# A change to a kernel

A Trainium2 kernel in raw Bass. Each change is traced through the code before it is run; then its result is given, and at the end why.

## The inputs

From the reference program:

~~~python
D_MODEL = 1024
BATCH = 1
SEQ = 2048
DEPTH = 1
HEAD_DIM = 64
D_DIFF = D_MODEL // 2
D_DIL = D_MODEL - D_DIFF
DIFF_V_DIM = 2 * HEAD_DIM
N_HEADS_DIFF = D_DIFF // DIFF_V_DIM
N_HEADS_DIL = D_DIL // HEAD_DIM
D_MIX = D_DIFF + D_DIL
D_IN = 3 * D_DIFF + 3 * D_DIL
DIL_PATTERNS = ((128, 1), (512, 4), (2048, 16))
DIL_BLOCK = 64
Q_BLOCK = 128
D_FF = 4 * D_MODEL
D_PLE = 256
ROPE_THETA = 10000.0
NORM_EPS = 1e-6
SUBLN_EPS = 1e-5
NEG_INF = -1e30
kernel_name = "hybrid_diffattn_dilated_encoder_layer"
_drawn_inputs = setup_inputs
def setup_inputs(seed: int = 0) -> dict:
    key = jax.random.key(seed)
    ks = jax.random.split(key, 20)
    f32 = jnp.float32
    nrm = lambda k, shape, s: jax.random.normal(k, shape, f32) * s
    gain = lambda k, shape: 1.0 + 0.05 * jax.random.normal(k, shape, f32)
    return {
        "x": jax.random.normal(ks[0], (BATCH, SEQ, D_MODEL), f32),
        "p": jax.random.normal(ks[1], (DEPTH, BATCH, SEQ, D_PLE), f32),
        "w_in": nrm(ks[2], (DEPTH, D_MODEL, D_IN), D_MODEL ** -0.5),
        "w_out": nrm(ks[3], (DEPTH, D_MIX, D_MODEL), D_MIX ** -0.5),
        "g_mix": gain(ks[4], (DEPTH, D_MODEL)),
        "lambda_q1": nrm(ks[5], (DEPTH, HEAD_DIM), 0.1),
        "lambda_k1": nrm(ks[6], (DEPTH, HEAD_DIM), 0.1),
        "lambda_q2": nrm(ks[7], (DEPTH, HEAD_DIM), 0.1),
        "lambda_k2": nrm(ks[8], (DEPTH, HEAD_DIM), 0.1),
        "g_subln": gain(ks[9], (DEPTH, DIFF_V_DIM)),
        "g_mlp": gain(ks[10], (DEPTH, D_MODEL)),
        "w_up": nrm(ks[11], (DEPTH, D_MODEL, D_FF), D_MODEL ** -0.5),
        "w_down": nrm(ks[12], (DEPTH, D_FF, D_MODEL), 0.5 * D_FF ** -0.5),
        "g_ple": gain(ks[13], (DEPTH, D_MODEL)),
        "w_ple_gate": nrm(ks[14], (DEPTH, D_MODEL, D_MODEL), D_MODEL ** -0.5),
        "w_ple_proj": nrm(ks[15], (DEPTH, D_PLE, D_MODEL), D_PLE ** -0.5),
        "g_final": gain(ks[16], (D_MODEL,)),
    }
def setup_inputs(seed=0):
    import zlib
    import numpy as np
    out = dict(_drawn_inputs(seed))
    spreads = {}
    factors = {'lambda_q1': 8.0, 'lambda_k2': 3.149, 'g_ple': 7.338}
    for name, (base, spread) in spreads.items():
        noise = np.random.default_rng([zlib.crc32(name.encode()), seed]).standard_normal(out[name].shape)
        drawn = base * np.exp(spread * noise) if base else spread * noise
        out[name] = __import__('jax').numpy.asarray(drawn.astype(out[name].dtype))
    for name, factor in factors.items():
        out[name] = (out[name] * factor).astype(out[name].dtype)
    return out
~~~

## The kernel

This version passes the check below. Parts that the changes do not touch are left out, as marked.

~~~python
from collections import namedtuple
from contextlib import ExitStack
import numpy as np
import concourse.bass as bass
from concourse import mybir
P = 128
SEQ = 2048
DM = 1024
TILES = SEQ // P
PAIRS = TILES // 2
KC = DM // P
HD = 64
GROUP = 512
MAPS = GROUP // HD
# ... lines 15 to 18 left out
SCALE = HD ** -0.5
NEG = -1e30
PATTERNS = ((128, 1), (512, 4), (2048, 16))
RADIUS = 64
# ... lines 23 to 48 left out
class Fixed:
    def __init__(self, kit):
# ... lines 51 to 53 left out
        self.lam_in = sb("lam_in", [P, 4, HD])
        self.lam_prod = sb("lam_prod", [P, 2, HD])
# ... lines 56 to 58 left out
        self.gain_in = sb("gain_in", [P, 2 * HD])
        self.gain = sb("gain", [P, 2 * HD])
# ... lines 61 to 81 left out
def project_phase(kit, block, fixed):
    nc, D = kit.nc, kit.dram
# ... lines 84 to 90 left out
    BLOCKS = SEQ // GROUP
# ... lines 92 to 94 left out
    with ExitStack() as mem:
# ... lines 96 to 99 left out
        rot = sb("rot", [P, 2, SEQ])
# ... lines 101 to 104 left out
        xt_hi = sb("xt_hi", [P, KC, SEQ], F32R)
        xt_lo = sb("xt_lo", [P, KC, SEQ], F32R)
# ... lines 107 to 150 left out
        def split_views(w, n, k):
# ... lines 152 to 154 left out
            return (by_half(w, n)[:, :, 4 * k:4 * k + 4].rearrange("p h c (m d) -> p (c m) h d", d=HD // 2),
                    raw.rearrange("p c (m h d) -> p (c m) h d", h=2, d=HD // 2))
# ... lines 157 to 160 left out
        def store_v(sp, n, t):
# ... lines 162 to 164 left out
            sp.dma_start(D[("vd", "vg")[kind]][t * P:(t + 1) * P, pair * PW:(pair + 1) * PW],
                         hl[:, j % 4, :PW].bitcast(F32)).then_inc(stored[j % 4], 16)
        if True:
            @block.sync
            def _(sp):
# ... lines 170 to 179 left out
                def store_qk(i):
                    kind, pair, g = QK_PAIRS[i // BLOCKS]
                    b = i % BLOCKS
                    for ab in range(2):
                        for u in range(2):
                            if u == 0:
                                sp.wait_ge(rope_hi, 2 * i + ab + 1)
                            else:
                                sp.wait_ge(rope_lo, 2 * i + ab + 1)
                            sp.dma_start(D["qkt"][kind, g, pair, ab, u, :, b * GROUP:(b + 1) * GROUP],
                                         hl[:, 2 * ab + u].bitcast(F32)).then_inc(stored[2 * ab + u], 16)
# ... lines 191 to 216 left out
            def _(act):
# ... lines 218 to 236 left out
                def qk_hi(i):
                    for ab in range(2):
                        act.wait_ge(rope_done, 2 * i + ab + 1)
                        act.wait_ge(stored[2 * ab], 16 * (V_UNITS // 4 + i))
                        nc.scalar.activation(hl[:, 2 * ab], prod[:, 2 * ab], ACT.Copy, scale=factor(i)).then_inc(rope_hi, 1)
# ... lines 242 to 266 left out
            def _(dve):
# ... lines 268 to 295 left out
                def products(i):
                    b = i % BLOCKS
                    cols = slice(b * GROUP, (b + 1) * GROUP)
                    banks = [(V_UNITS + 2 * i + ab) % BANKS for ab in range(2)]
                    for k in range(4):
                        ab, cs = (0, 1, 0, 1)[k], (0, 1, 1, 0)[k]
                        dve.wait_ge(acc_done, V_UNITS + 2 * i + ab + 1)
                        if k % 2 == 0 and i:
                            dve.wait_ge(rope_lo, 2 * i + k // 2 - 1)
                        nc.vector.tensor_tensor(prod[:, k], acc[:, banks[ab]], rot[:, cs, cols],
                                                ALU.mult).then_inc(prod_done, 1)
                def qk_lo(i):
                    for ab in range(2):
                        dve.wait_ge(rope_hi, 2 * i + ab + 1)
                        dve.wait_ge(stored[2 * ab + 1], 16 * (V_UNITS // 4 + i))
                        nc.vector.scalar_tensor_tensor(out=hl[:, 2 * ab + 1], in0=prod[:, 2 * ab], scalar=factor(i),
                                                       in1=hl[:, 2 * ab].bitcast(F32), op0=ALU.mult, op1=ALU.subtract
# ... lines 313 to 336 left out
            def _(pool):
# ... lines 338 to 352 left out
                def rope(i):
                    for ab in range(2):
                        pool.wait_ge(prod_done, 4 * i + 2 * ab + 2)
                        nc.gpsimd.tensor_tensor(prod[:, 2 * ab], prod[:, 2 * ab], prod[:, 2 * ab + 1],
                                                (ALU.subtract, ALU.add)[ab]).then_inc(rope_done, 1)
# ... lines 358 to 374 left out
            def _(pe):
# ... lines 376 to 396 left out
                        pe.wait_ge(lo_done, 2 * t + 2)
                    bank_free(u)
                    toks = slice(t * P, (t + 1) * P)
                    for c in range(KC):
                        ins = matmul3(nc, acc[:, u % BANKS, :PW], xt_hi[:, c, toks], xt_lo[:, c, toks],
                                      by_chunk(w_hi, n)[:, c], by_chunk(w_lo, n)[:, c], c == 0, c == KC - 1)
                    ins.then_inc(acc_done, 1)
                def project(n, b):
                    pe.wait_ge(w_lo_done, 2 * n + 2)
                    cols = slice(b * GROUP, (b + 1) * GROUP)
                    for ab in range(2):
                        u = V_UNITS + ((n - NV) * BLOCKS + b) * 2 + ab
                        bank_free(u)
                        for c in range(KC):
                            ins = matmul3(nc, acc[:, u % BANKS], by_half(w_hi, n)[:, ab, c], by_half(w_lo, n)[:, ab, c],
                                          xt_hi[:, c, cols], xt_lo[:, c, cols], c == 0, c == KC - 1)
                        ins.then_inc(acc_done, 1)
                pe.wait_ge(const_in, 32)
                turn(0)
                for n in range(NV):
                    for t in range(TILES):
                        if n == 0 and t + 1 < TILES:
                            turn(t + 1)
                        values(n, t)
                for n in range(NV, LAST):
                    for b in range(BLOCKS):
                        project(n, b)
                for t in range(TILES):
                    values(LAST, t)
        def store_last(sp, t):
            store_v(sp, LAST, t)
        def wait_qk_stored(sp):
            for k in range(4):
                sp.wait_ge(stored[k], 16 * (V_UNITS // 4 + QK_UNITS))
        def wait_all_stored(sp):
            for k in range(4):
                sp.wait_ge(stored[k], 16 * (V_UNITS // 4 + QK_UNITS + TILES // 4))
        def wait_qk_buffers(sp):
            sp.wait_ge(acc_done, QK_END)
            sp.wait_ge(prod_done, 4 * QK_UNITS)
            sp.wait_ge(rope_lo, 2 * QK_UNITS)
            sp.wait_ge(w_lo_done, 2 * (LAST + 1))
        def wait_products(eng):
            eng.wait_ge(acc_done, QK_END + TILES)
        def wait_banks(pe):
            pe.wait_ge(v_done, V_UNITS + TILES)
        def wait_constants(dve):
            dve.wait_ge(lam_done, 1)
            dve.wait_ge(gain_done, 1)
    return Projected(store_last, wait_qk_stored, wait_all_stored, wait_qk_buffers, wait_products, wait_banks,
                     wait_constants)
Differed = namedtuple("Differed", "sync_rest pool_rest wait_head2 wait_values wait_results wait_stored")
def differential_phase(kit, block, fixed, project):
    nc, D = kit.nc, kit.dram
    HEADS, VD, KT = MAPS // 2, 2 * HD, SEQ // P
    HALF = SEQ // 2
    STEPS = HEADS * TILES
# ... lines 454 to 460 stand in the diff
        kt_hi, kt_lo, v = [None, None], [None, None], [None, None]
        kt_hi[0], kt_lo[0] = sb("kt_hi0", [P, 2, SEQ], F32R), sb("kt_lo0", [P, 2, SEQ], F32R)
        v[0] = sb("v0", [P, KT, VD])
        qs = sb("qs", [P, 2, 2, QT], F32R)
        kt_hi[1], kt_lo[1] = sb("kt_hi1", [P, 2, SEQ], F32R), sb("kt_lo1", [P, 2, SEQ], F32R)
        v[1] = sb("v1", [P, KT, VD])
        e = sb("e", [P, 2, 2, SEQ])
        a_row = sb("a_row", [P, 2, SEQ])
        at = sb("at", [P, 2, KT, P])
        neg_half = sb("neg_half", [P, 2, 2])
        neg_max = sb("neg_max", [P, 2, 2])
        sums = sb("sums", [P, 2, 2, 2])
        den = sb("den", [P, 4, 2])
        rec = sb("rec", [P, 1])
        coef = sb("coef", [P, 1])
        o = sb("o", [P, 2, VD])
        o_junk = sb("o_junk", [P, VD])
        ssq = sb("ssq", [P, 2])
        eps = sb("eps", [P, 1])
        mean = sb("mean", [P, 1])
        rstd = sb("rstd", [P, 2])
        out = sb("out", [P, 2, VD])
        assert sb.next <= FIXED + 158 * KB
        ident, half, gain, neg_lam = fixed.ident, fixed.half, fixed.gain, fixed.neg_lam
        turned = ps("turned", [P, 512])
        pv = ps("pv", [P, 512])
        scores = ps("scores", [P, 2 * RING, 512])
        k_in, q_in, stored, v_in = (kit.sem_pair("c_" + s) for s in ("k_in", "q_in", "stored", "v_in"))
        names = "scored halved negmax exp den rec coef a a_turned at pv o ssq eps mean rstd out"
        S = {name: kit.sem("c_" + name) for name in names.split()}
        def bank(n, u):
            b = (4 * n + u + 1) % RING
            return scores[:, 2 * b:2 * b + 2].rearrange("p b k -> p (b k)")
        def rows(g, h, ab, u):
            return D["qkt"][0, g, h // 2, ab, u, h % 2 * HD:h % 2 * HD + HD].rearrange("(m d) s -> d m s", d=32)
        def load_q(sp, m):
            if m >= 2:
                sp.wait_ge(S["scored"], 4 * 4 * (m - 1))
            for k in range(4):
                sp.dma_start(qs[32 * k:32 * k + 32, m % 2].bitcast(F32),
                             rows(0, m // 4, k % 2, k // 2)[:, :, m % 4 * QT:m % 4 * QT + QT]
                             ).then_inc(q_in[m % 2], 16)
        def load_k(sp, h):
            if h >= 2:
                sp.wait_ge(S["scored"], 4 * TILES * (h - 1))
            for u, kt in enumerate((kt_hi, kt_lo)):
                for k in range(4):
                    sp.dma_start(kt[h % 2][32 * k:32 * k + 32].bitcast(F32),
                                 rows(1, h, k % 2, u)).then_inc(k_in[h % 2], 16)
        def load_v(sp, h):
            if h >= 2:
                sp.wait_ge(S["pv"], 4 * TILES * (h - 1))
            sp.dma_start(v[h % 2][:], D["vd"][:, h * VD:(h + 1) * VD].rearrange("(t p) d -> p t d", p=P)
                         ).then_inc(v_in[h % 2], 16)
        def store(sp, n):
            h, t = n // TILES, n % TILES
            sp.wait_ge(S["out"], n + 1)
            sp.dma_start(D["od"][t * P:(t + 1) * P, h * VD:(h + 1) * VD], out[:, n % 2]).then_inc(stored[n % 2], 16)
        def sync_steps(sp, steps):
            for n in steps:
                if n % 4 == 2 and n // 4 + 2 < STEPS // 4:
                    load_q(sp, n // 4 + 2)
                if n >= 3:
                    store(sp, n - 3)
                if n % TILES == 4 and n >= TILES and n // TILES + 1 < HEADS:
                    load_k(sp, n // TILES + 1)
                    load_v(sp, n // TILES + 1)
        def root(pool, n):
            s, first = n % 2, den[:, n % 4, 0:1]
            pool.wait_ge(S["den"], n + 1)
            pool.wait_ge(S["mean"], n)
            nc.gpsimd.tensor_scalar(eps[:], first, first, SUBLN_EPS, ALU.mult, ALU.mult).then_inc(S["eps"], 1)
            pool.wait_ge(S["eps"], n + 1)
            pool.wait_ge(S["ssq"], n + 1)
            pool.wait_ge(S["rstd"], n)
            nc.gpsimd.tensor_scalar(mean[:], ssq[:, s:s + 1], 1.0 / VD, eps[:],
                                    ALU.mult, ALU.add).then_inc(S["mean"], 1)
            pool.wait_ge(S["mean"], n + 1)
            if n >= 2:
                pool.wait_ge(S["out"], n - 1)
            nc.gpsimd.tensor_tensor(rstd[:, s:s + 1], mean[:], half[:], ALU.pow).then_inc(S["rstd"], 1)
        if True:
            @block.sync
            def _(sp):
                project.wait_qk_buffers(sp)
                project.wait_qk_stored(sp)
                load_q(sp, 0)
                load_k(sp, 0)
                load_v(sp, 0)
                load_q(sp, 1)
                for t in range(TILES):
                    project.store_last(sp, t)
                project.wait_all_stored(sp)
                project.wait_products(sp)
                load_k(sp, 1)
                load_v(sp, 1)
                sync_steps(sp, range(SPLIT))
            @block.scalar
            def _(act):
                def exp(n, u):
                    m, f = UNITS[u]
                    act.wait_ge(S["negmax"], 2 * n + m + 1)
                    if n >= 2:
                        act.wait_ge(S["a"], 2 * (n - 2) + f + 1)
                    nc.scalar.activation(e[:, n % 2, m, f * HALF:(f + 1) * HALF], bank(n, u),
                                         ACT.Exp, bias=neg_max[:, n % 2, m:m + 1],
                                         accum_out=sums[:, n % 2, m, f:f + 1]).then_inc(S["exp"], 1)
                def a_copy(n, g):
                    act.wait_ge(S["a_turned"], n * 4 + g + 1)
                    if n >= 2:
                        act.wait_ge(S["pv"], 4 * (n - 2) + g + 1)
                    nc.scalar.copy(at[:, n % 2, 4 * g:4 * g + 4].rearrange("p c t -> p (c t)"), turned[:]).then_inc(S["at"], 1)
                def o_copy(n):
                    act.wait_ge(S["pv"], 4 * n + 4)
                    if n >= 2:
                        act.wait_ge(S["out"], n - 1)
                    nc.scalar.copy(o[:, n % 2], pv[:, :VD]).then_inc(S["o"], 1)
                def square(n):
                    act.wait_ge(S["o"], n + 1)
                    act.wait_ge(S["ssq"], n)
                    if n >= 2:
                        act.wait_ge(S["mean"], n - 1)
                    nc.scalar.activation(o_junk[:], o[:, n % 2], ACT.Square,
                                         accum_out=ssq[:, n % 2:n % 2 + 1]).then_inc(S["ssq"], 1)
                for n in range(-2, STEPS + 2):
                    for q in range(4):
                        k, u = (n + 1, q + 2) if q < 2 else (n + 2, q - 2)
                        if q == 0 and n >= 2:
                            o_copy(n - 2)
                        if 0 <= k < STEPS:
                            exp(k, u)
                        if 0 <= n < STEPS:
                            a_copy(n, q)
                        if q == 1 and n >= 2:
                            square(n - 2)
            @block.vector
            def _(dve):
                def maximum(n, u):
                    m, f = UNITS[u]
                    dve.wait_ge(S["scored"], 4 * n + u + 1)
                    if n:
                        dve.wait_ge(S["negmax"], 2 * n + m - 1)
                    nc.vector.tensor_reduce(neg_half[:, m, f:f + 1], bank(n, u),
                                            AX.X, ALU.max, negate=True).then_inc(S["halved"], 1)
                def whole(n, m):
                    dve.wait_ge(S["halved"], 4 * n + 2 * m + 2)
                    if n >= 2:
                        dve.wait_ge(S["exp"], 4 * (n - 2) + 2 * m + 2)
                    nc.vector.tensor_tensor(neg_max[:, n % 2, m:m + 1], neg_half[:, m, 0:1], neg_half[:, m, 1:2],
                                            ALU.min).then_inc(S["negmax"], 1)
# ... lines 611 to 639 left out
                project.wait_constants(dve)
                for n in range(-2, STEPS + 2):
                    for q in range(4):
                        if n + 2 < STEPS:
                            maximum(n + 2, q)
                        if q == 0 and 0 <= n < STEPS:
                            combine(n, 1)
                        if q % 2 == 1 and n + 2 < STEPS:
# ... lines 648 to 650 left out
                        if q == 2 and 0 <= n + 1 < STEPS:
                            denominators(n + 1)
                            reciprocal(n + 1)
                            coefficient(n + 1)
                        if q == 3 and 0 <= n + 1 < STEPS:
                            combine(n + 1, 0)
            @block.gpsimd
            def _(pool):
                for n in range(SPLIT):
                    root(pool, n)
            @block.tensor
            def _(pe):
                def score(n, u):
                    m, f = UNITS[u]
                    h, t, U = n // TILES, n % TILES, 4 * n + u
                    if u == 0:
                        pe.wait_ge(q_in[n // 4 % 2], 64 * (n // 8 + 1))
                    if t == 0 and u == 0:
                        pe.wait_ge(k_in[h % 2], 128 * (h // 2 + 1))
                    if U == 2:
                        project.wait_banks(pe)
                    if U >= RING:
                        pe.wait_ge(S["exp"], U - RING + 1)
                    queries = qs[:, n // 4 % 2, m, t % 4 * P:t % 4 * P + P]
                    for b in range(2):
                        cols = slice(f * HALF + b * 512, f * HALF + b * 512 + 512)
                        found = scores[:, (U + 1) % RING * 2 + b]
                        nc.tensor.matmul(found, queries, kt_hi[h % 2][:, m, cols], start=True, stop=False)
                        ins = nc.tensor.matmul(found, queries, kt_lo[h % 2][:, m, cols], start=False, stop=True)
                    ins.then_inc(S["scored"], 1)
                def turn(n, g):
                    pe.wait_ge(S["a"], 2 * n + g // 2 + 1)
                    pe.wait_ge(S["at"], 4 * n + g)
                    for c in range(4):
                        ins = nc.tensor.transpose(turned[:, c * P:(c + 1) * P],
                                                  a_row[:, n % 2, (4 * g + c) * P:(4 * g + c + 1) * P], ident[:])
                    ins.then_inc(S["a_turned"], 1)
                def values(n, g):
                    h, s = n // TILES, n % 2
                    if g == 0:
                        pe.wait_ge(S["o"], n)
                        pe.wait_ge(v_in[h % 2], 16 * (h // 2 + 1))
                    pe.wait_ge(S["at"], 4 * n + g + 1)
                    for c in range(4 * g, 4 * g + 4):
                        ins = nc.tensor.matmul(pv[:, :VD], at[:, s, c], v[h % 2][:, c], start=(c == 0), stop=(c == KT - 1))
                    ins.then_inc(S["pv"], 1)
                for n in range(-2, STEPS + 1):
                    for q in range(4):
                        if n + 2 < STEPS:
                            score(n + 2, q)
                        if 0 <= n < STEPS:
                            turn(n, q)
                        if 0 <= n - 1 < STEPS:
                            values(n - 1, q)
        def sync_rest(sp):
            sync_steps(sp, range(SPLIT, STEPS + 3))
        def pool_rest(pool):
            for n in range(SPLIT, STEPS):
                root(pool, n)
        def wait_head2(eng):
            eng.wait_ge(S["scored"], 4 * TILES * (HEADS - 1))
            eng.wait_ge(S["pv"], 4 * TILES * (HEADS - 1))
        def wait_values(eng):
            eng.wait_ge(S["pv"], 4 * STEPS)
        def wait_results(eng):
            eng.wait_ge(S["o"], STEPS)
        def wait_stored(sp):
            for s in range(2):
                sp.wait_ge(stored[s], 16 * STEPS // 2)
    return Differed(sync_rest, pool_rest, wait_head2, wait_values, wait_results, wait_stored)
def dilated_phase(kit, block, fixed, differ):
    nc, D = kit.nc, kit.dram
    HEADS, NP = MAPS, len(PATTERNS)
    WORK = NP * PAIRS
    EDGE = RADIUS
    VW = 2 * HD + 2
    W1 = HD + 1
    KEYS = P + 2 * RADIUS
    SUB = [TILES // d for _, d in PATTERNS]
    CHUNKS = [n + 1 if n > 1 else 1 for n in SUB]
    BASE = [0, CHUNKS[0], CHUNKS[0] + CHUNKS[1] * PATTERNS[1][1]]
    N_CHUNKS = BASE[2] + CHUNKS[2] * PATTERNS[2][1]
    V_LOADS = [16 * (d + 2 if n > 1 else 1) for (_, d), n in zip(PATTERNS, SUB)]
    STORES = [16 * (d if n > 1 else 1) for (_, d), n in zip(PATTERNS, SUB)]
    with ExitStack() as mem:
        ps = lambda name, shape: mem.enter_context(nc.psum_tensor("b_" + name, shape, F32))
        early = Places(nc, "b_", FIXED)
        v = early("v", [P, N_CHUNKS, VW])
        q4 = early("q4", [P, 4, SEQ // 4], F32R)
        masks = early("masks", [P, 4, KEYS])
        assert early.next <= FIXED + 40 * KB
        late = Places(nc, "b_", FIXED + 40 * KB)
        beyond = Places(nc, "b_", FIXED + 158 * KB)
        kt, qs = [None, None], [None, None]
        for s, sb in enumerate((beyond, late)):
            kt[s] = sb(f"kt{s}", [P, 2, SEQ + 2 * EDGE], F32R)
            qs[s] = sb(f"qs{s}", [P, SEQ], F32R)
        k4 = beyond("k4", [P, 2, 4, SEQ // 4 + 2 * EDGE], F32R)
        k16 = late("k16", [P, 2, 16, SEQ // 16], F32R)
        q16 = late("q16", [P, 16, SEQ // 16], F32R)
        masked = late("masked", [P, 4, 2, KEYS])
        e = late("e", [P, 4, 2, KEYS])
        et = late("et", [P, 2, 4, P])
        nout = late("nout", [P, NP, TILES, W1])
        md_all = late("md_all", [P, NP, TILES, HEADS, 2])
        assert late.next <= FIXED + 152 * KB
        ident = fixed.ident
        pv = ps("pv", [P, 2, 4 * P])
        scores = ps("scores", [P, 4, 2, KEYS])
        turned = ps("turned", [P, 2, 4, P])
        const_in, zeroed = kit.sem("b_const_in"), kit.sem("b_zeroed")
        k_in, q_in = kit.sem_pair("b_k_in"), kit.sem_pair("b_q_in")
        v_in, stored = ([kit.sem(f"b_{s}{p}") for p in range(NP)] for s in ("v_in", "stored"))
        md_stored = kit.sem("b_md_stored")
        names = "scored masked exp e_turn et pv out spread4 spread16 md"
        S = {name: kit.sem("b_" + name) for name in names.split()}
        MASK, EXP, TURN, VALUES, OUT = 1, 2, 3, 4, 5
        LAST = OUT
        TOTAL = HEADS * WORK
        def head(w):
            return w // WORK
        def pattern(w):
            return w % WORK // PAIRS
        def tile_of(w, s):
            t = w % PAIRS * 2 + s
            return t // SUB[pattern(w)], t % SUB[pattern(w)]
        def used(w, t):
            return t if pattern(w) < 2 else t[:, :, :P]
        if True:
            @block.sync
            def _(sp):
                def load_qk(h):
                    rows = lambda g, ab, u: D["qkt"][1, g, h // 4, ab, u, h % 4 * 32:h % 4 * 32 + 32]
                    if h >= 2:
                        sp.wait_ge(S["scored"], (h - 2) * WORK + PAIRS)
                        sp.wait_ge(S["spread4"], 3 * (h - 1))
                        sp.wait_ge(S["spread16"], 3 * (h - 1))
                    for k in range(4):
                        sp.dma_start(qs[h % 2][32 * k:32 * k + 32].bitcast(F32), rows(0, k % 2, k // 2)
                                     ).then_inc(q_in[h % 2], 16)
                    for u in range(2):
                        for k in range(4):
                            sp.dma_start(kt[h % 2][32 * k:32 * k + 32, u, EDGE:EDGE + SEQ].bitcast(F32),
                                         rows(1, k % 2, u)).then_inc(k_in[h % 2], 16)
                def load_v(h, p):
                    d, n, b = PATTERNS[p][1], SUB[p], BASE[p]
                    src = D["vg"][:, h * HD:(h + 2) * HD].rearrange("(k r) x -> r k x", r=d)
                    dst = v[:, b:b + CHUNKS[p] * d, 1:1 + 2 * HD].rearrange("p (r c) x -> p r c x", r=d)
                    if n == 1:
                        sp.dma_start(dst[:, :, 0], src.rearrange("r k x -> k r x")).then_inc(v_in[p], 16)
                        return
                    for r in range(d):
                        sp.dma_start(dst[:, r, 1:n], src[r, RADIUS:RADIUS + (n - 1) * P].rearrange(
                            "(c p) x -> p c x", p=P)).then_inc(v_in[p], 16)
                    sp.dma_start(dst[RADIUS:, :, 0], src[:, :RADIUS].rearrange("r k x -> k r x")).then_inc(v_in[p], 16)
                    sp.dma_start(dst[:RADIUS, :, n], src[:, n * P - RADIUS:].rearrange(
                        "r k x -> k r x")).then_inc(v_in[p], 16)
                def by_token(t, p):
                    d, n = PATTERNS[p][1], SUB[p]
                    if n == 1:
                        return [t.rearrange("(k r) x -> k r x", r=d)]
                    return [t.rearrange("(c p r) x -> r p c x", p=P, r=d)[r] for r in range(d)]
                def store(h, p):
                    sp.wait_ge(S["out"], h * WORK + (p + 1) * PAIRS)
                    views = by_token(D["nd"][p].rearrange("s h d -> s (h d)")[:, bass.ts(h, HD)], p)
                    for r, view in enumerate(views):
                        n = TILES // len(views)
# ... lines 818 to 824 stand in the diff
                differ.sync_rest(sp)
                differ.wait_values(sp)
                load_qk(1)
                for h in range(HEADS):
                    for p in range(NP):
                        store(h, p)
                        if h % 2 and h + 1 < HEADS:
                            sp.wait_ge(S["pv"], h * WORK + (p + 1) * PAIRS)
                            load_v(h + 1, p)
                        if p == 0 and h + 2 < HEADS:
                            load_qk(h + 2)
                sp.wait_ge(S["md"], NP * HEADS)
                for p in range(NP):
                    views = by_token(D["md"][p].rearrange("s h c -> s (h c)"), p)
                    for r, view in enumerate(views):
                        n = TILES // len(views)
                        sp.dma_start(view, md_all[:, p, r * n:(r + 1) * n].rearrange("p t h c -> p t (h c)")
                                     ).then_inc(md_stored, 16)
                differ.wait_stored(sp)
                for p in range(NP):
                    sp.wait_ge(stored[p], STORES[p] * HEADS)
                sp.wait_ge(md_stored, sum(STORES))
            @block.scalar
            def _(act):
                def exp(w):
                    act.wait_ge(S["masked"], 2 * w + 2)
                    if w >= 4:
                        act.wait_ge(S["e_turn"], w - 3)
                    h, p = head(w), pattern(w)
                    for s in range(2):
                        t = w % PAIRS * 2 + s
                        nc.scalar.activation(used(w, e[:, w % 4])[:, s], used(w, masked[:, w % 4])[:, s], ACT.Exp,
                                             bias=md_all[:, p, t, h, 0:1], scale=-1.0).then_inc(S["exp"], 1)
                def e_copy(w):
                    act.wait_ge(S["e_turn"], w + 1)
                    if w >= 2:
                        act.wait_ge(S["pv"], w - 1)
                    c = 4 if pattern(w) < 2 else 2
                    nc.scalar.copy(et[:, w % 2, :c], turned[:, w % 2, :c]).then_inc(S["et"], 1)
                for w in range(TOTAL + LAST):
                    if EXP <= w < TOTAL + EXP:
                        exp(w - EXP)
                    if TURN <= w < TOTAL + TURN:
                        e_copy(w - TURN)
            @block.vector
            def _(dve):
                def mask(w):
                    dve.wait_ge(S["scored"], w + 1)
                    if w >= 4:
                        dve.wait_ge(S["exp"], 2 * w - 6)
                    h, p = head(w), pattern(w)
                    for s in range(2):
                        j, t = tile_of(w, s)[1], w % PAIRS * 2 + s
                        if SUB[p] == 1:
                            allowed, found = masks[:, 3, RADIUS:RADIUS + P], scores[:, w % 4, s, s * P:s * P + P]
                        else:
                            allowed = masks[:, 0 if j == 0 else 2 if j == SUB[p] - 1 else 1]
# ... lines 882 to 884 left out
                def output(w):
                    h, p = head(w), pattern(w)
                    dve.wait_ge(S["pv"], w + 1)
                    if w % PAIRS == 0 and h:
                        dve.wait_ge(stored[p], h * STORES[p])
                        dve.wait_ge(S["md"], NP * (h - 1) + p + 1)
# ... lines 891 to 900 left out
            def _(pool):
# ... lines 902 to 905 left out
                def spread(h, p):
                    pool.wait_ge(q_in[h % 2], 64 * (h // 2 + 1))
                    pool.wait_ge(k_in[h % 2], 128 * (h // 2 + 1))
                    if h:
                        pool.wait_ge(S["scored"], (h - 1) * WORK + (p + 1) * PAIRS)
                    d, name = PATTERNS[p][1], (None, "spread4", "spread16")[p]
                    q_out = (None, q4, q16)[p]
                    by_class = lambda t: t.bitcast(F32).rearrange("p (k r) -> p r k", r=d)
                    nc.gpsimd.tensor_copy(q_out[:], by_class(qs[h % 2][:])).then_inc(S[name], 1)
                    for u in range(2):
                        k_out = k4[:, u, :, EDGE:EDGE + SEQ // 4] if p == 1 else k16[:, u]
                        nc.gpsimd.tensor_copy(k_out, by_class(kt[h % 2][:, u, EDGE:EDGE + SEQ])).then_inc(S[name], 1)
                def sums(h, p):
                    pool.wait_ge(S["out"], h * WORK + (p + 1) * PAIRS)
                    nc.gpsimd.tensor_copy(md_all[:, p, :, h, 1], nout[:, p, :, h % 2 * HD]).then_inc(S["md"], 1)
                zero(0, kt[0][:, :, :EDGE])
                zero(1, kt[0][:, :, EDGE + SEQ:])
                zero(2, k4[:, :, :, :EDGE])
                zero(3, k4[:, :, :, EDGE + SEQ // 4:])
                differ.wait_head2(pool)
                for p in range(2):
                    d, b = PATTERNS[p][1], BASE[p]
                    edge = v[:, b:b + CHUNKS[p] * d].rearrange("p (r c) x -> p r c x", r=d)
                    zero(4 + 2 * p, edge[:RADIUS, :, 0])
                    zero(5 + 2 * p, edge[RADIUS:, :, SUB[p]])
# ... lines 931 to 933 left out
                differ.pool_rest(pool)
                differ.wait_values(pool)
                zero(10, kt[1][:, :, :EDGE])
                zero(11, kt[1][:, :, EDGE + SEQ:])
                spread(0, 1)
                spread(0, 2)
                for h in range(HEADS):
                    for p in range(NP):
# ... lines 942 to 945 left out
            def _(pe):
                def score(w):
# ... lines 948 to 950 left out
                    if w % WORK == 0:
                        pe.wait_ge(q_in[h % 2], 64 * (h // 2 + 1))
                        pe.wait_ge(k_in[h % 2], 128 * (h // 2 + 1))
# ... lines 954 to 959 left out
                    for s in range(2):
                        r, j = tile_of(w, s)
                        first = j * P
                        queries = (qs[h % 2], q4[:, r % 4], q16[:, r])[p][:, first:first + P]
                        for u in range(2):
                            if p == 0:
                                keys = kt[h % 2][:, u, first:first + KEYS]
# ... lines 967 to 982 left out
                def values(w):
                    h, p = head(w), pattern(w)
                    if w == 0:
                        differ.wait_results(pe)
                    if w % PAIRS == 0:
                        pe.wait_ge(v_in[p], (h // 2 + 1) * V_LOADS[p])
# ... lines 989 to 992 left out
                    for s in range(2):
                        r, j = tile_of(w, s)
                        for c in range(chunks):
                            ins = nc.tensor.matmul(pv[:, w % 2, s * W1:(s + 1) * W1], et[:, w % 2, s * chunks + c],
                                                   v[:, BASE[p] + r * CHUNKS[p] + j + c, side:side + W1],
# ... lines 998 to 1019 left out
def mix_phase(kit):
    nc, D = kit.nc, kit.dram
    G, NP, H = 2, len(PATTERNS), MAPS
    with ExitStack() as mem:
# ... lines 1024 to 1033 left out
        nd = sb("nd", [P, 2, NP * H, HD])
        md = sb("md", [P, 2, NP, H, 2])
        top = sb("top", [P, H])
        below = sb("below", [P, NP, H])
        weight = sb("weight", [P, NP, H])
        wden = sb("wden", [P, NP, H])
        total = sb("total", [P, H])
        rtotal = sb("rtotal", [P, H])
        share = sb("share", [P, NP, H])
        parts = sb("parts", [P, NP, H * HD])
        two = sb("two", [P, H * HD])
# ... lines 1045 to 1059 left out
        S = {name: kit.sem("d_" + name) for name in names.split()}
        with nc.Block() as block:
            @block.sync
            def _(sp):
# ... lines 1064 to 1066 left out
                def load_attention(a):
                    sp.wait_ge(S["parts"], a.n - 1 + START)
                    sp.wait_ge(S["m_turn"], a.n * 2 - 2 + START)
                    for k in range(NP):
# ... lines 1071 to 1149 left out
            def _(dve):
# ... lines 1151 to 1154 left out
                def maxima(a):
# ... lines 1156 to 1161 left out
                    nc.vector.tensor_tensor(below[:], top[:].unsqueeze(1).to_broadcast([P, NP, H]), md[:, a.s, :, :, 0],
                                            ALU.subtract).then_inc(S["below"], 1)
                def merge(a):
# ... lines 1165 to 1172 left out
                    nc.vector.tensor_tensor(share[:], weight[:], rtotal[:].unsqueeze(1).to_broadcast([P, NP, H]),
# ... lines 1174 to 1176 left out
                    nc.vector.tensor_tensor(
                        parts[:].rearrange("p k (h d) -> p (k h) d", d=HD), nd[:, a.s],
                        share[:].rearrange("p k h -> p (k h)").unsqueeze(2).to_broadcast([P, NP * H, HD]),
# ... lines 1180 to 1246 left out
            def _(pe):
                def turn(a, bank, src, before, done, gate):
                    gate(a)
                    for b in range(2):
                        pe.wait_ge(S[before], a.n * 2 + (b - 1 + START))
                        for c in range(4):
                            ins = nc.tensor.transpose(bank[:, b, c * P:(c + 1) * P],
                                                      src[:, a.s, (4 * b + c) * P:(4 * b + c + 1) * P], ident[:])
# ... lines 1255 to 1260 left out
                def project(a):
# ... lines 1262 to 1275 left out
                def step(a, first, more):
                    if more:
                        turn(a.next(1), m_turned, mixed, "m_lo", "m_turn", mixed_ready)
                    project(a)
# ... lines 1280 to 1283 left out
    nc, D = kit.nc, kit.dram
# ... lines 1285 to 1307 left out
        S = {name: kit.sem("e_" + name) for name in names.split()}
# ... lines 1309 to 1482 left out
def gate_phase(kit):
    nc, D = kit.nc, kit.dram
    G, PC = 2, D_PLE // P
# ... lines 1486 to 1514 left out
        S = {name: kit.sem("f_" + name) for name in names.split()}
# ... lines 1516 to 1755 left out
def shape_constants():
    inv = (10000.0 ** (-np.arange(0, HD, 2) / HD)).astype(np.float32)
    ang = np.arange(SEQ, dtype=np.float32)[:, None] * inv[None, :]
# ... lines 1759 to 1761 left out
    near = np.abs(i - RADIUS - q) <= RADIUS
    kinds = (near & (i >= RADIUS), near, near & (i < P + RADIUS),
             near & (i >= RADIUS) & (i < P + RADIUS))
    masks = np.where(np.stack(kinds, 1), 0.0, NEG)
    return {"masks": np.ascontiguousarray(masks, np.float32), "rot": np.ascontiguousarray(rot, np.float32), "ident": np.eye(P, dtype=np.float32)}
INPUTS = {
    "x": (SEQ, DM), "p": (SEQ, D_PLE), "w_in": (DM, 6 * GROUP), "w_out": (DM, DM), "g_mix": (DM,),
    "lambda_q1": (1, HD), "lambda_k1": (1, HD), "lambda_q2": (1, HD), "lambda_k2": (1, HD),
    "g_subln": (2 * HD,), "g_mlp": (DM,), "w_up": (DM, D_FF), "w_down": (D_FF, DM), "g_ple": (DM,),
    "w_ple_gate": (DM, DM), "w_ple_proj": (D_PLE, DM), "g_final": (DM,),
}
def kernel(**inputs):
# ... lines 1774 to 1783 left out
    dram["out"] = nc.dram_tensor("out_dram", (SEQ, DM), F32, kind="ExternalOutput").ap()
    for name, shape, dt in [
        ("qkt", (2, 2, 2, 2, 2, P, SEQ), F32),
        ("vd", (SEQ, GROUP), F32),
        ("vg", (SEQ, GROUP), F32),
        ("od", (SEQ, GROUP), F32),
        ("nd", (len(PATTERNS), SEQ, MAPS, HD), F32),
        ("md", (len(PATTERNS), SEQ, MAPS, 2), F32),
        ("h", (SEQ, DM), F32),
        ("h2", (SEQ, DM), F32),
# ... lines 1794 to 1798 left out
    return result.results[0]["out_dram"].reshape(1, SEQ, DM)
~~~

## The check

Each version is built for the chip and then run in the instruction-level simulator with its race detector on. The run must end, and the outputs must be finite and agree with the reference within bounds. A version can fail by a data race, a semaphore race, a deadlock, NaN or inf, wrong values, a read of memory that it has not written, or a refusal by the build. The simulator fills memory that was never written with NaN and refuses most reads of bytes that still belong to an earlier tile.

## Change 1, to the kernel above

~~~diff
--- before.py
+++ after.py
@@ -454,7 +454,7 @@
     UNITS = tuple((m, f) for m in range(2) for f in range(2))
     QT = 4 * P
     RING = 3
-    SPLIT = 50
+    SPLIT = 40
     with ExitStack() as mem:
         ps = lambda name, shape: mem.enter_context(nc.psum_tensor("c_" + name, shape, F32))
         sb = Places(nc, "c_", FIXED)
@@ -818,7 +818,7 @@
                         first = 1 - h % 2
                         sp.dma_start(view, nout[:, p, r * n:(r + 1) * n, first:first + HD]).then_inc(stored[p], 16)
                 load_qk(0)
-                differ.wait_head2(sp)
+                pass
                 sp.dma_start(masks[:], D["masks"][:]).then_inc(const_in, 16)
                 for p in range(NP):
                     load_v(0, p)
~~~

### Trace

1. Hunks, in order.
   - Hunk 1: `SPLIT` goes from 50 to 40. It moves the cut between `sync_steps(sp, range(SPLIT))` and `sync_rest`, and between `for n in range(SPLIT): root(pool, n)` and `pool_rest`.
   - Hunk 2: `differ.wait_head2(sp)` becomes `pass`. The sync queue's `masks` load and `load_v(0, p)` then follow `load_qk(0)` directly. Waits lost with it: `scored` >= 192 and `pv` >= 192 (4 * 16 * 3).

2. Which bytes do those loads write? `early = Places(nc, "b_", FIXED)`.
   - SUB is [16, 4, 1], CHUNKS is [17, 5, 1], BASE is [0, 17, 37], and N_CHUNKS is 53.
   - `v` takes 53 * 130 * 4 = 27560 bytes, `q4` 8192, so `masks` covers about 35752 to 39848 past FIXED.
   - In the differential phase `kt_hi[0]` is 0 to 16384, `kt_lo[0]` 16384 to 32768, and `v[0]` 32768 to 40960, in the printed order of the `sb` calls.
   - So `masks` lies in `v[0]`, and the dilated `v` lies over `kt_hi[0]` and most of `kt_lo[0]`. This takes `Places` to lay tensors out consecutively from its base; its body is left out, but the 40 KB assertions agree.

3. Who reads those bytes late? Slot 0 serves heads 0 and 2, that is, steps 32 to 47 for the second use. `score` reads `kt_hi[h % 2]` and `kt_lo[h % 2]`, and `values` reads `v[h % 2][:, c]` up to step 47. The removed wait asked exactly for steps 0 to 47 to be scored and multiplied.

4. Does a remaining sync wait still give that? Last trips of `range(40)`:
   - n = 36: `load_k(sp, 3)` waits `scored` >= 128, and `load_v(sp, 3)` waits `pv` >= 128.
   - n = 38: `load_q(sp, 11)` waits `scored` >= 160.
   - n = 39: `store(sp, 36)` waits `out` >= 37.

   `load_qk(0)` has h = 0, so its `if h >= 2` waits are skipped. The strongest known facts are then step 36's output and step 39's scores. Nothing covers `values(37..47)` or `score(40..47)`.

5. Could an indirect chain order them? `out` of step 36 follows `o`, which follows `pv` >= 148. It says nothing of later PE steps. `values(40, g)` waits only `o`, `v_in` and `at`, none of which the masks load increments. The `v_in` pair of the differential phase is named "c_v_in", separate from "b_v_in". The two sides are unordered: the sync DMA writes `masks` into `v[0]` bytes while PE still reads them for head 2. The skill page on DMA gives ordering by completion semaphore only, so no queue property helps.

6. Is it reached on every schedule? After `out` >= 37 the sync queue meets no wait before the masks DMA. PE must still run some of head 2; step 7 bounds how far it gets.

7. Effect of SPLIT on Pool. Pool runs `root(0..39)`, then four zeros, then `differ.wait_head2(pool)`, and only afterwards `differ.pool_rest(pool)` with `root(40)`. Can `pv` reach 192 without `root(40)`?
   - `rstd` for step 40 is missing. The DVE lines that raise `out` are left out, but `root` waits `out` for reuse of `rstd`, so the output of step 40 evidently consumes it, and `out` stops at 40.
   - `o_copy(n)` waits `out` >= n - 1: n = 41 needs 40 and goes; n = 42 needs 41 and stalls, so `o` = 42.
   - `values(42, 0)` waits `o` >= 42 and goes, so `pv` reaches 172. `values(43, 0)` waits `o` >= 43 and stops.

   Pool needs 192: a cycle, hence a deadlock. With 50, `root(49)` was issued before this wait and `pv` could reach 192.

8. Which comes first? The deadlock needs PE to reach `values(43)`. The masks load is released at `out` >= 37, before that point, and `values(40..42)` still read `v[0]` without order against it. `load_v(0, p)` likewise writes over `kt_hi[0]` and `kt_lo[0]` against scores up to about step 44. The conflicting pair is met while the queues are still moving.

9. Remaining checks. `load_q` and `load_k` calls are neither lost nor doubled: `range(40)` and `range(40, STEPS + 3)` partition the same steps. `load_qk(0)` writes at FIXED + 158 KB, above the differential phase's asserted end. These are harmless.

10. Forecast: two certain faults, an unordered DMA write over `v[0]` and the head 2 keys, and a later Pool cycle. The race is met first, so a data race is expected; a hang is the alternative if the detector reports late.

Verdict before the run: it fails with a data race (chance of passing: 2 in 100).

### Result

The version failed with a data race.

~~~text
RaceCondition: Single-core race (core 0)
WRITE(b_masks_14623) without proper synchronization with prior op READ(c_v0_5433) which is PE instruction #5110, but this WRITE is only synchronized with PE instructions through #5068. The current op is SDMA packets on HWDGE queue of SP (qSPDynamicHW) engines 0,1,2,3,4,5,6,7,8,9,10,11,12,13,14,15 (#373 on engine 0).
Prior Instruction I-12997 :  PE Matmult out=[dt.float32@c_pv_set:[[512, 128], [1, 128]]] in=[dt.float32@c_v0_5433_set+640:[[2048, 128], [1, 128]], dt.float32@c_at_5440_set+640:[[4096, 128], [1, 128]]] start_tensor_calc=False stop_tensor_calc=False tile_size=(128, 128) tile_position=(0, 0) 
Current Instruction I-14650 :  SP DMACopy out=[dt.float32@b_masks_14623_set:[[1024, 128], [1, 1024]]] in=[dt.float32@masks_dram_set:[[1024, 128], [1, 1024]]] queue=qSPDynamicHW mode=Copy oob_is_err=True cce_op=AluOpType.bypass single_packet=False ant_dge_precooked=True  update:S[b_const_in]+=16
~~~

## Trying a fix

Step 5 found it: `b_masks` is written over `c_v0`, whose reader, PE #5110, lies past #5068, the last PE instruction ordered before the write. The repair must order these loads and, by step 7, run `root(40)` onwards before Pool's `differ.wait_head2(pool)`.

~~~diff
--- before.py
+++ after.py
@@ -819,10 +819,9 @@
                         sp.dma_start(view, nout[:, p, r * n:(r + 1) * n, first:first + HD]).then_inc(stored[p], 16)
                 load_qk(0)
-                pass
+                differ.sync_rest(sp)
+                differ.wait_values(sp)
                 sp.dma_start(masks[:], D["masks"][:]).then_inc(const_in, 16)
                 for p in range(NP):
                     load_v(0, p)
-                differ.sync_rest(sp)
-                differ.wait_values(sp)
                 load_qk(1)
                 for h in range(HEADS):
@@ -923,4 +922,5 @@
                 zero(2, k4[:, :, :, :EDGE])
                 zero(3, k4[:, :, :, EDGE + SEQ // 4:])
+                differ.pool_rest(pool)
                 differ.wait_head2(pool)
                 for p in range(2):
@@ -932,5 +932,4 @@
                 for k in (0, VW - 1):
                     nc.gpsimd.memset(v[:, :, k], 1.0).then_inc(zeroed, 1)
-                differ.pool_rest(pool)
                 differ.wait_values(pool)
                 zero(10, kt[1][:, :, :EDGE])
~~~

The loads now follow `pv` >= 256, so every differential read of their bytes is over. `SPLIT` stays 40 and the removed wait stays out. Stores from step 37 and roots from step 40 no longer stand behind a wait that needs them, which closes the hidden cycle. No count or space total changes. The remaining risk is a dependency in Pool's left-out lines 931 to 933, which likely only fill constants; a pass is expected. Chance of passing: 91 in 100.

The patched version passed the check.

The run confirms the patched order in the simulator; the version was not run on a chip. It over-orders: `masks` and `load_v(0, p)` need only head 2, yet now wait for all four heads, so overlap with head 3 is lost. Pool's later zeros wait likewise. "Stores from step 37" stood behind no such wait: the failing version had `pass` there. The Pool move was never tested alone. Of Pool's lines 931 to 933, the patch's diff prints 932 and 933, which set two columns of `v` to 1.0. Line 931 is not printed, so moving `pool_rest` across it rested on a guess.

## Why change 1 failed

The deciding rule is that a DMA write over bytes that an engine reads must be ordered after those reads, by a semaphore wait or an explicit drain that gives this directly or through a chain. The Trainium skill's architecture overview calls unsynced concurrent access to one memory a real hazard, so a chip could read mask bytes as values; this was not run there. Before the change, `differ.wait_head2(sp)` protected `masks` and each `load_v(0, p)`, since 192 covers all of head 2.

The trace in hindsight. The forecast was right. Steps 2, 3 and 6 decided it, with the unordered pair that step 5 names. The race reported on chunk 5 of `v[0]`, the first that `masks` touches, agrees with the byte layout that step 2 took from an unseen `Places`.

Step 4's "Nothing covers `values(37..47)` or `score(40..47)`" is likely too wide. If only matmuls and transposes are numbered, 48 a step, the read is likely in step 38, and #5068 is the last matmul of `score(40, 2)`, after the first two groups of `values(37)`. Step 5's "It says nothing of later PE steps" is likely false for the same reason: `out` is raised in left-out DVE lines, and the DVE queue also runs `maximum`, which waits for `scored` of later steps.

Step 7's "`pv` reaches 172" is not established. `turn(43, 0)` precedes `values(42, 0)` on PE and waits `a` >= 87, which DVE raises only at q = 3 of its n = 42 pass. The left-out DVE lines decide whether `pv` stops at 168. Either is below 192, so the cycle stays likely, but step 10's "certain" rests on unseen lines and no run showed a hang. Step 8 leans on the same point: if `turn(43, 0)` stalls, PE reaches neither `values(42)` nor `values(43)`, and the cycle closes without them. The patched version issues the roots from step 40 before Pool's wait, so it lacks this cycle.

To carry over. When a wait is dropped before a DMA into bytes that an earlier phase used, lay out both phases in bytes and compare the last read or write of those bytes with all that the waits left on the issuing queue imply, directly or through a chain. When a split point moves too, check that the work before a wait can still bring its semaphore to the awaited value.
